# A change to a kernel

A Trainium2 kernel in Tile. Each change is traced through the code before it is run; then its result is given, and at the end why.

## The inputs

From the reference program:

~~~python
D_MODEL = 1024
BATCH = 1
SEQ = 256
DEPTH = 2
N_HEADS = 16
HEAD_DIM = 64
ATTN_DIM = N_HEADS * HEAD_DIM
ROT_DIM = HEAD_DIM // 4
ROPE_THETA = 500000.0
D_FF = 2816
FFN_RESIDUAL_WEIGHT = 0.5
N_A_LAYERS = DEPTH // 2
N_B_LAYERS = DEPTH - N_A_LAYERS
DILATION_PAIRS = ((128, 1), (512, 4), (2048, 16))
MOBA_BLOCK = 256
MOBA_TOPK = 3
MOBA_Q_CHUNK = 32
RMS_EPS = 1e-6
kernel_name = 'hybrid_dilated_moba_yoco'
_drawn_inputs = setup_inputs
def setup_inputs(seed: int = 0) -> dict:
    key = jax.random.key(seed)
    ks = jax.random.split(key, 18)
    f32 = jnp.float32
    def w(k, shape, fan_in):
        return jax.random.normal(k, shape, f32) * (fan_in ** -0.5)
    def gain(k, shape):
        return 1.0 + 0.02 * jax.random.normal(k, shape, f32)
    return {
        'x': jax.random.normal(ks[0], (BATCH, SEQ, D_MODEL), f32),
        'ffn1_norm': gain(ks[1], (DEPTH, D_MODEL)),
        'ffn1_w_gate': w(ks[2], (DEPTH, D_MODEL, D_FF), D_MODEL),
        'ffn1_w_up': w(ks[3], (DEPTH, D_MODEL, D_FF), D_MODEL),
        'ffn1_w_down': w(ks[4], (DEPTH, D_FF, D_MODEL), D_FF),
        'mix_norm': gain(ks[5], (DEPTH, D_MODEL)),
        'ffn2_norm': gain(ks[6], (DEPTH, D_MODEL)),
        'ffn2_w_gate': w(ks[7], (DEPTH, D_MODEL, D_FF), D_MODEL),
        'ffn2_w_up': w(ks[8], (DEPTH, D_MODEL, D_FF), D_MODEL),
        'ffn2_w_down': w(ks[9], (DEPTH, D_FF, D_MODEL), D_FF),
        'a_w_qkv': w(ks[10], (N_A_LAYERS, D_MODEL, 3 * ATTN_DIM), D_MODEL),
        'a_w_o': w(ks[11], (N_A_LAYERS, ATTN_DIM, D_MODEL), ATTN_DIM),
        'kv_norm': gain(ks[12], (D_MODEL,)),
        'kv_w': w(ks[13], (D_MODEL, 2 * ATTN_DIM), D_MODEL),
        'b_w_q': w(ks[14], (N_B_LAYERS, D_MODEL, ATTN_DIM), D_MODEL),
        'b_w_o': w(ks[15], (N_B_LAYERS, ATTN_DIM, D_MODEL), ATTN_DIM),
        'final_norm': gain(ks[16], (D_MODEL,)),
    }
def setup_inputs(seed=0):
    import zlib
    import numpy as np
    out = dict(_drawn_inputs(seed))
    spreads = {}
    factors = {'ffn1_norm': 4.464,
     'mix_norm': 6.527,
     'ffn2_norm': 5.076,
     'kv_norm': 8.0,
     'final_norm': 2.859}
    for name, (base, spread) in spreads.items():
        noise = np.random.default_rng([zlib.crc32(name.encode()), seed]).standard_normal(out[name].shape)
        drawn = base * np.exp(spread * noise) if base else spread * noise
        out[name] = __import__('jax').numpy.asarray(drawn.astype(out[name].dtype))
    for name, factor in factors.items():
        out[name] = (out[name] * factor).astype(out[name].dtype)
    return out
~~~

## The kernel

This version passes the check below. Parts that the changes do not touch are left out, as marked.

~~~python
from contextlib import ExitStack
import numpy as np
import concourse.bass as bass
import concourse.tile as tile
from concourse import mybir
from concourse.masks import make_identity
from concourse._compat import with_exitstack
F32 = mybir.dt.float32
F32R = mybir.dt.float32r
AF = mybir.ActivationFunctionType
ALU = mybir.AluOpType
P = 128
S = 256
NT = S // P
D = 1024
KD = D // P
F = 2816
KF = F // P
H = 16
DH = 64
HG = 4
NG = H // HG
ROT = 16
HALF = ROT // 2
FAST = (2, 4, 6, 7)
Q = 32
LEAD = 4
EPS = 1e-6
SCALE = DH ** -0.5
BIG = 1e30
GAINS = [("ffn1_norm", 0), ("mix_norm", 0), ("ffn2_norm", 0), ("kv_norm", None),
         ("ffn1_norm", 1), ("mix_norm", 1), ("ffn2_norm", 1)]
LAST_O = ("o", H // 2 - 1)
GX = len(GAINS) * KD
def shape_constants():
    inv = np.float32(500000.0) ** (-np.arange(HALF, dtype=np.float32) / np.float32(HALF))
    ang = np.arange(S, dtype=np.float32)[:, None] * inv.astype(np.float32)[None, :]
    cos, sin = np.cos(ang).astype(np.float32), np.sin(ang).astype(np.float32)
    rot = np.zeros((NT, P, 2, ROT), np.float32)
    for t in range(NT):
        c, s = cos[t * P:(t + 1) * P], sin[t * P:(t + 1) * P]
        rot[t, :, 0] = np.concatenate([c, c], axis=1)
        rot[t, :, 1] = np.concatenate([-s, s], axis=1)
    diff = np.arange(S)[:, None] - np.arange(S)[None, :]
    causal = diff >= 0
    count = np.zeros((S, S), np.float32)
    for window, dil in ((128, 1), (512, 4), (2048, 16)):
        count += causal & (diff <= window) & (diff % dil == 0)
    masks = np.zeros((2, P, 3 * P), np.float32)
    for i, c in enumerate((count, causal.astype(np.float32))):
        with np.errstate(divide="ignore"):
            m = np.where(c > 0, np.log(np.maximum(c, 1)) / SCALE, -BIG).astype(np.float32)
        masks[i, :, :P] = m[:P, :P]
        masks[i, :, P:] = m[P:]
    return rot, masks
@with_exitstack
def trunk(ctx: ExitStack, tc: tile.TileContext, a: dict, out: bass.AP):
    nc = tc.nc
    PS = bass.MemoryType.PSUM
    const = ctx.enter_context(tc.tile_pool(name="const", bufs=1))
    rawp = ctx.enter_context(tc.tile_pool(name="rawp", bufs=4))
    wp = ctx.enter_context(tc.tile_pool(name="wp", bufs=8))
    xp = ctx.enter_context(tc.tile_pool(name="xp", bufs=1))
    ap_ = ctx.enter_context(tc.tile_pool(name="ap", bufs=22))
    ep = ctx.enter_context(tc.tile_pool(name="ep", bufs=5))
    pp = ctx.enter_context(tc.tile_pool(name="pp", bufs=2))
    sp = ctx.enter_context(tc.tile_pool(name="sp", bufs=4))
    accp = ctx.enter_context(tc.tile_pool(name="accp", bufs=5, space=PS))
    trp = ctx.enter_context(tc.tile_pool(name="trp", bufs=3, space=PS))
    def atile(shape, dt=F32, name="a"):
        return ap_.tile(shape, dt, tag="a", name=name)
    def acc(name):
        return accp.tile([P, 512], F32, tag="acc", name=name)
    def flat(ap):
        return ap.rearrange("p c n -> p (c n)")
    def parts_of(hi, lo, src, scale=1.0, later=None):
        def rest():
            if isinstance(scale, float):
                return first, nc.vector.tensor_sub(lo, src, hi.bitcast(F32))
            return first, nc.vector.scalar_tensor_tensor(lo, src, scale, hi.bitcast(F32), op0=ALU.mult, op1=ALU.subtract)
        first = nc.scalar.activation(hi, src, AF.Copy, scale=scale)
        (later or (lambda call: call()))(rest)
    def etile(name, dt=F32):
        return ep.tile([P, S], dt, tag="e", name=name)
    def trt(name):
        return trp.tile([P, 512], F32, tag="tr", name=name)
    both = const.tile([P, GX + KD * S], F32, name="gains_hT")
    gT, hT = both[:, :GX], both[:, GX:].rearrange("p (k s) -> p k s", s=S)
    def load_x(engine, k, end):
        cols = slice(GX + k * S if k else 0, GX + end * S)
        engine.dma_start(both[:, cols], a["gains_xT"][:, cols])
    early = rawp.tile([P, 2, 2, 512], F32, tag="raw", name="raw_0")
    for i, n in enumerate(("gate", "up")):
        nc.scalar.dma_start(early[:, 0, i, :S], a[f"ffn1_w_{n}"][0][:P, :S])
    load_x(nc.scalar, 1, 2)
    BF16 = mybir.dt.bfloat16
    fill = nc.const_aps.tensor(1.0, [P, 512], BF16)
    busy = trt("busy")
    for i in range(9):
        nc.tensor.matmul(busy, fill[:, :P], fill, start=True, stop=True)
    mean = const.tile([P, 1], F32, name="mean")
    nc.vector.memset(mean, 1.0 / D)
    expo = const.tile([P, 1], F32, name="expo")
    nc.vector.memset(expo, -0.5)
    def table(func, after):
        scrap = sp.tile([P, 1], F32, tag="scrap", name="scrap")
        nc.scalar.activation(scrap, after, func, scale=0.0)
    table(AF.Silu, expo)
    ident = const.tile([P, P], F32, name="ident")
    make_identity(nc, ident)
    blocks_mean = const.tile([P, P], F32, name="blocks_mean")
    same = const.tile([P, Q], F32, name="same")
    nc.gpsimd.tensor_tensor(same, ident[:, :Q], ident[:, Q:2 * Q], op=ALU.add)
    for b in range(2, P // Q):
        nc.gpsimd.tensor_tensor(same, same, ident[:, b * Q:(b + 1) * Q], op=ALU.add)
    nc.gpsimd.tensor_scalar(blocks_mean.rearrange("p (b i) -> p b i", i=Q),
                            same.rearrange("p (o i) -> p o i", o=1).to_broadcast([P, P // Q, Q]), 1.0 / D, None,
                            op0=ALU.mult)
    rot = const.tile([P, NT, 2, ROT], F32, name="rot")
    masks = const.tile([P, 2, 3 * P], F32, name="masks")
    gfin = const.tile([P, D], F32, name="gfin")
    def late_constants():
        nc.sync.dma_start(rot, a["rot"].rearrange("t p c n -> p t c n"))
        nc.sync.dma_start(masks, a["masks"].rearrange("i p n -> p i n"))
        nc.sync.dma_start(gfin, a["final_norm"].rearrange("(o d) -> o d", o=1).to_broadcast([P, D]))
    marks = {}
    def queued(p):
        stack = ExitStack()
        for ins in marks.get(p, ()):
            stack.enter_context(tc.issue_after(ins.ins))
        return stack
    def unit(name, k, n, srcs, behind=()):
        raw = rawp.tile([P, k, n], F32, tag="raw", name=f"raw_{name}")
        for dst, src in srcs:
            nc.sync.dma_start(raw if dst is None else raw[:, :, dst], src)
        pieces = []
        behind = iter(behind)
        for j in range(0, k, 1024 // n):
            kk = min(1024 // n, k - j)
            wh = wp.tile([P, kk, n], F32R, tag="wh", name=f"wh_{name}_{j}")
            wl = wp.tile([P, kk, n], F32R, tag="wl", name=f"wl_{name}_{j}")
            r = raw[:, j:j + kk, :]
            with queued(next(behind, None)):
                nc.scalar.activation(wh, r, AF.Copy)
                nc.vector.tensor_sub(wl, r, wh.bitcast(F32))
            for i in range(kk):
                pieces.append((wh[:, i, :], wl[:, i, :]))
        return pieces
    def rows(w, k0, k, c0, n):
        return w[k0 * P:(k0 + k) * P, c0:c0 + n].rearrange("(k p) n -> p k n", p=P)
    def product(accs, xh, xl, ws, first, last):
        for ac, (wh, wl) in zip(accs, ws):
            nc.tensor.matmul(ac, xh, wh, start=first, stop=False)
        for ac, (wh, wl) in zip(accs, ws):
            nc.tensor.matmul(ac, xh, wl, start=False, stop=False)
        for ac, (wh, wl) in zip(accs, ws):
            nc.tensor.matmul(ac, xl, wh, start=False, stop=last)
    def products_t(acs, wss, xs, first, last, between=None):
        for ac, ws in zip(acs, wss):
            for i, ((wh, wl), x) in enumerate(zip(ws, xs)):
                nc.tensor.matmul(ac, wh, flat(x), start=first and i == 0, stop=False)
            if between is not None:
                between()
                between = None
        for ac, ws in zip(acs, wss):
            for i, ((wh, wl), x) in enumerate(zip(ws, xs)):
                nc.tensor.matmul(ac[:, :S], wl, x[:, 0, :], start=False, stop=last and i == len(ws) - 1)
    def gain(k, gi, name, tag="x"):
        x = xp.tile([P, 2, S], F32R, tag=f"{tag}{k}", name=f"x_{name}_{k}")
        g = gT[:, gi * KD + k:gi * KD + k + 1]
        parts_of(x[:, 0, :], x[:, 1, :], hT[:, k, :], g)
        return x
    def by_token(xs):
        return [lambda k, t=t: tuple(xs[k][:, i, t * P:(t + 1) * P] for i in range(2)) for t in range(NT)]
    class Norm:
        def __init__(self, gi, name):
            self.gi, self.name, self.x, self.late, self.col, self.row = gi, name, [], [], None, None
        def block(self, k):
            self.scale(k)
            self.square(k)
        def scale(self, k):
            self.x.append(gain(k, self.gi, self.name))
        def square(self, k):
            if k == 0:
                self.ss = sp.tile([P, S], F32, tag="ss", name=f"ss_{self.name}", bufs=1)
                nc.scalar.activation(self.ss, hT[:, k, :], AF.Square)
            else:
                sq = etile(f"sq_{self.name}_{k}")
                nc.scalar.activation(sq, hT[:, k, :], AF.Square)
                nc.gpsimd.tensor_tensor(self.ss, self.ss, sq, op=ALU.add)
        def two_squares(self, k):
            sq = atile([P, 2, S], name=f"sq_{self.name}_{k}")
            nc.scalar.activation(sq, hT[:, k:k + 2, :], AF.Square)
            if k:
                nc.vector.tensor_add(self.two, self.two, sq)
            else:
                self.two = sq
            if k == KD - 2:
                self.ss = sp.tile([P, S], F32, tag="ss", name=f"ss_{self.name}", bufs=1)
                nc.vector.tensor_add(self.ss, self.two[:, 0], self.two[:, 1])
        def finish(self):
            ps = trt(f"col_{self.name}")
            for t in range(NT):
                nc.tensor.matmul(ps[:, t:t + 1], self.ss[:, t * P:(t + 1) * P], mean, start=True, stop=True)
            v = sp.tile([P, NT], F32, tag="var", name=f"v_{self.name}")
            marks[self.name] = [nc.vector.tensor_scalar_add(v, ps[:, :NT], EPS)]
            r = sp.tile([P, NT], F32, tag="rms", name=f"c_{self.name}")
            nc.gpsimd.tensor_tensor(r, v, expo.to_broadcast([P, NT]), op=ALU.pow)
            self.col = [r[:, t:t + 1] for t in range(NT)]
        def fold(self):
            turned = etile(f"t_{self.name}")
            nc.vector.transpose(turned, self.ss)
            self.part = sp.tile([P, S // Q], F32, tag="part", name=f"part_{self.name}")
            nc.vector.tensor_reduce(self.part, turned.rearrange("p (c j) -> p c j", j=Q), axis=mybir.AxisListType.X,
                                    op=ALU.add)
        def gather(self):
            ps = trt(f"row_{self.name}")[:, :S // Q]
            nc.tensor.matmul(ps, blocks_mean, self.part, start=True, stop=True)
            v = sp.tile([P, S // Q], F32, tag="vars", name=f"w_{self.name}")
            marks[self.name] = [nc.vector.tensor_scalar_add(v, ps, EPS)]
            self.root = sp.tile([P, S // Q], F32, tag="root", name=f"d_{self.name}")
            nc.gpsimd.tensor_tensor(self.root, v, expo.to_broadcast([P, S // Q]), op=ALU.pow)
        def total(self):
            def small(n):
                return sp.tile([P, S // Q], F32, tag="small", name=f"{n}_{self.name}", bufs=6)
            half, pair, quarter, all_, self.var = [small(n) for n in ("half", "pair", "quarter", "all", "w")]
            for to, of in ((0, 1), (1, 0)):
                nc.scalar.activation(half[to * DH:(to + 1) * DH], self.part[of * DH:(of + 1) * DH], AF.Copy)
            nc.vector.tensor_add(pair, self.part, half)
            for to in range(P // Q):
                of = to ^ 1
                nc.scalar.activation(quarter[to * Q:(to + 1) * Q], pair[of * Q:(of + 1) * Q], AF.Copy)
            nc.vector.tensor_add(all_, pair, quarter)
            marks[self.name] = [nc.vector.tensor_scalar(self.var, all_, 1.0 / D, EPS, op0=ALU.mult, op1=ALU.add)]
        def rooted(self):
            self.root = sp.tile([P, S // Q], F32, tag="root", name=f"d_{self.name}")
            nc.gpsimd.tensor_tensor(self.root, self.var, expo.to_broadcast([P, S // Q]), op=ALU.pow)
        def columns(self):
            r = sp.tile([P, NT], F32, tag="rms", name=f"c_{self.name}")
            for b in range(P // Q):
                own = slice(b * Q, (b + 1) * Q)
                nc.gpsimd.tensor_copy(r[own], self.root[own, b::P // Q])
            self.col = [r[:, t:t + 1] for t in range(NT)]
        def no_product(self, column):
            self.fold()
            self.total()
            self.rooted()
            if column:
                self.columns()
        def spread(self):
            self.row = sp.tile([P, S], F32, tag="row", name=f"r_{self.name}", bufs=1)
            nc.vector.transpose(self.row.rearrange("p (c j) -> p c j", j=Q),
                                self.root.rearrange("p (c o) -> p c o", o=1).to_broadcast([P, S // Q, Q]))
        def xs(self):
            return by_token(self.x)
    class Agenda:
        def __init__(self):
            self.now, self.calls = 0.0, []
        def after(self, wait, call, *args):
            self.calls.append((self.now + wait, call, args))
            self.calls.sort(key=lambda c: c[0])
        def soon(self, call):
            self.after(0.7, call)
        def run_next(self):
            at, call, args = self.calls.pop(0)
            self.now = max(self.now, at)
            call(*args)
        def run(self, steps):
            for cost in steps:
                if cost is None:
                    self.run_next()
                    continue
                self.now += cost
                while self.calls and self.calls[0][0] <= self.now:
                    self.run_next()
    class Pieces:
        def __init__(self, specs):
            self.specs, self.raws, self.parts, self.rest, self.behind = specs, [], [], [], None
        def load(self, u):
            while len(self.raws) <= min(u, len(self.specs) - 1):
                name, k, n, srcs = self.specs[len(self.raws)]
                raw = rawp.tile([P, k, n], F32, tag="raw", name=f"raw_{name}")
                for dst, src in srcs:
                    nc.sync.dma_start(raw if dst is None else raw[:, :, dst], src)
                self.raws.append(raw)
        def split(self, i):
            end = 2 * len(self.specs)
            while len(self.parts) <= min(i, end - 1):
# ... lines 289 to 294 left out
                wh, wl = [wp.tile([P, k, n], F32R, tag=tag, name=f"{tag}_{name}_{j}") for tag in ("wh", "wl")]
                nc.scalar.activation(wh, raw, AF.Copy)
                self.parts.append([(wh[:, r, :], wl[:, r, :]) for r in range(k)])
                self.rest.append(lambda wl=wl, raw=raw, wh=wh: nc.vector.tensor_sub(wl, raw, wh.bitcast(F32)))
                with queued(self.behind):
                    while len(self.rest) > (m < end - 1):
                        self.rest.pop(0)()
        def __getitem__(self, i):
            return self.get(i)
        def get(self, i, lead=LEAD):
            self.split(i + lead)
            return self.parts[i]
    def joined(ac, name, s=None):
        s = etile(f"j_{name}") if s is None else s
        nc.scalar.activation(s, ac[:, S:], AF.Copy)
        nc.vector.tensor_add(s, ac[:, :S], s)
        return s
    def quarter_sums(x, hi, lo, name):
        q = atile([P, 4, P], name=f"q_{name}")
        x = x.rearrange("p a (t n) -> p (a t) n", n=P)
        nc.vector.tensor_sub(q[:, :2], x[:, 0::3], x[:, 1:2].to_broadcast([P, 2, P]))
        nc.vector.tensor_add(q[:, 2], q[:, 1], x[:, 0])
        nc.vector.tensor_sub(q[:, 3], x[:, 2], q[:, 2])
        rest = []
        parts_of(hi, lo, flat(q), later=rest.append)
        return rest
    def ffn_blocks(name, wg, wu, norm, first=None, beside=(), sums=None, queue=(), columns=False):
        blocks, pairs, rest = [], {}, []
        def weights(f, n):
            j = 2 * f + 2 * (n == "u")
            return unit(f"{name}_{n}{f}", KD, S, [(None, rows(wu if n == "u" else wg, 0, KD, f * P, S))], queue[j:j + 2])
        def both(f, pair):
            acs = [acc(f"{name}_{n}{f}") for n in "gu"]
            cols = slice(f % 2 * P, (f % 2 + 1) * P)
            products_t(acs, [[(wh[:, cols], wl[:, cols]) for wh, wl in w] for w in pair], norm.x, True, True)
            return acs
        def close(f, gate, up, g=None, u=None):
            g = joined(gate, f"{name}_g{f}") if g is None else g
            nc.vector.tensor_mul(g, g, norm.row)
            nc.scalar.activation(g, g, AF.Silu)
            u = joined(up, f"{name}_u{f}") if u is None else u
            nc.gpsimd.tensor_tensor(u, u, norm.row, op=ALU.mult)
            pair = f // 2
            if sums is not None and pair in sums:
                if f % 2 == 0:
                    pairs[pair] = atile([P, 2, S], name=f"act2_{name}_{f}")
                prod = pairs[pair][:, f % 2]
            else:
                prod = g
            nc.vector.tensor_mul(prod, g, u)
            x = atile([P, 2, S], F32R, name=f"act_{name}_{f}")
            parts_of(x[:, 0], x[:, 1], prod)
            while rest:
                rest.pop(0)()
            if prod is not g and f % 2:
                rest.extend(quarter_sums(pairs.pop(pair), *sums[pair], f"{name}_{f}"))
            blocks.append(x)
        done = []
        def close_all():
            if done and norm.row is None:
                norm.spread()
            for i, (f, *args) in enumerate(done[2:], 2):
                if len(args) == 2:
                    done[i] = early_joined(f, args)
            for args in done[:2]:
                close(*args)
            del done[:2]
        def early_joined(f, acs):
            return (f, *acs, *[joined(ac, f"{name}_{n}{f}", atile([P, 2, S], name=f"j_{name}_{n}{f}")[:, 0])
                               for n, ac in zip("gu", acs)])
        def opening():
            acs = [[(trt if 2 * i + j < 3 else acc)(f"{name}_{n}{i}") for j, n in enumerate("gu")] for i in range(4)]
            parts = []
            def split(raw, k, cols=slice(0, 512), by=2):
                wh, wl = parts[k]
                for i in range(0, 2, by):
                    nc.scalar.activation(wh[:, i:i + by, cols], raw[:, i:i + by, cols], AF.Copy)
                nc.vector.tensor_sub(wl[:, :, cols], raw[:, :, cols], wh[:, :, cols].bitcast(F32))
            def step(fs, *ks):
                sums = [(i, n) for i in fs for n in range(2)]
                wss = [[(wh[:, n, i * P:(i + 1) * P], wl[:, n, i * P:(i + 1) * P]) for wh, wl in parts[ks[0]:ks[-1] + 1]]
                       for i, n in sums]
                products_t([acs[i][n] for i, n in sums], wss, norm.x[ks[0]:ks[-1] + 1], ks[0] == 0, ks[-1] == KD - 1,
                           norm.gather if fs[0] == 3 else None)
            for k in range(KD):
                if k % 2 == 0:
                    raws = rawp.tile([P, 2, 2, 512], F32, tag="raw", name=f"raw_{k}") if k else early
                raw = raws[:, k % 2]
                parts.append([wp.tile([P, 2, 512], F32R, tag=tag, name=f"{tag}_0_{k}") for tag in ("wh", "wl")])
                first(k)
                if k == 0:
                    for i, w in enumerate((wg, wu)):
                        nc.sync.dma_start(raw[:, i, S:], w[:P, S:512])
                    split(raw, 0, slice(0, S), 1)
                    split(raw, 0, slice(S, 512))
                else:
                    for i, w in enumerate((wg, wu)):
                        nc.sync.dma_start(raw[:, i], w[k * P:(k + 1) * P, :512])
                    split(raw, k, by=1 if k == 1 else 2)
                if k >= KD // 2:
                    norm.two_squares(2 * k - KD)
                    if k == KD - 1:
                        norm.fold()
                if k == 0:
                    step((0, 1), k)
                    step((2, 3), k)
                elif k < KD - 2:
                    step(range(4), k)
            for i in range(4):
                step((i,), KD - 2, KD - 1)
                done.append(early_joined(i, acs[i]))
        if first is not None:
            opening()
        for f in range(4 if first is not None else 0, KF, 2):
            ws = [weights(f, n) for n in "gu"]
            if f == 0:
                acs = [[(trt if i and n == "u" else acc)(f"{name}_{n}{i}") for n in "gu"] for i in range(2)]
                for k, pair in enumerate(zip(*ws)):
                    for i in range(2):
                        for ac, (wh, wl) in zip(acs[i], pair):
                            cols = slice(i * P, (i + 1) * P)
                            products_t([ac], [[(wh[:, cols], wl[:, cols])]], norm.x[k:k + 1], k == 0, k == KD - 1)
                    while norm.late:
                        norm.late.pop(0)()
                    if k == KD - 3:
                        norm.no_product(columns)
                done += [(i, *acs[i]) for i in range(2)]
                continue
            pair = ws
# ... lines 424 to 432 left out
    def left_sums(homes):
        sums = {}
        for i, home in zip(FAST, homes):
            if home == "qkh":
                parts = ap_.tile([P, 2, 512], F32R, tag=home, name=f"left_{i}", bufs=2)
                sums[i] = (parts[:, 0], parts[:, 1])
            elif home == "pT":
                sums[i] = tuple(pp.tile([P, 512], F32R, tag=home, name=f"left_{i}_{j}") for j in range(2))
            else:
                sums[i] = tuple(xp.tile([P, 512], F32R, tag=f"{home[:2]}{int(home[2]) + j}", name=f"left_{i}_{j}")
                                for j in range(2))
        return sums
    def ffn(name, layer, which, norm, after, first=None, beside=(), homes=("kx4", "kx6", "qkh", "qkh"), queue=(), columns=False):
        wg, wu, wd = (a[f"ffn{which}_w_{n}"][layer] for n in ("gate", "up", "down"))
        sums = left_sums(homes)
        blocks = ffn_blocks(name, wg, wu, norm, first, beside, sums, queue, columns)
        if which == 1:
            table(AF.Exp, blocks[-1][:, 0, 0:1].bitcast(F32))
        down(f"{name}_d", wd, blocks, sums, after)
    def quartered(name, w, acts, sums, weight, collected, tail=2):
# ... lines 453 to 455 left out
        begun = set()
        def add(n, ac, x, ws, last=False):
            product([ac], *x, [ws], n not in begun, last)
            begun.add(n)
        def split(n, *srcs):
            k = sum(src.shape[1] for src in srcs)
            wh, wl = [wp.tile([P, k, 512], F32R, tag=tag, name=f"{tag}_{name}_{n}") for tag in ("wh", "wl")]
            at = 0
            for src in srcs:
                part = slice(at, at + src.shape[1])
                nc.scalar.activation(wh[:, part], src, AF.Copy)
                nc.vector.tensor_sub(wl[:, part], src, wh[:, part].bitcast(F32))
                at = part.stop
            return [(wh[:, i, :], wl[:, i, :]) for i in range(k)]
        def load(i):
            raw = rawp.tile([P, 4, 512], F32, tag="raw", name=f"raw_{name}_{i}")
# ... lines 472 to 475 left out
            ac = ap_.tile([P, 2, 512], F32, tag="qkl", name=f"sum_{name}_{i}ac", bufs=2)
            b, d = [xp.tile([P, 1, 512], F32, tag=f"x{n + j}", name=f"sum_{name}_{i}{'bd'[j]}") for j in range(2)]
# ... lines 478 to 485 left out
        def fast(i, ws):
            b11, b21, b22, ta, tc, tb, td = ws
            l7, l5, l6, l3 = [tuple(v[:, j * P:(j + 1) * P] for v in sums[i]) for j in range(4)]
            x = [[blocks[t][2 * i + k] for k in range(2)] for t in range(NT)]
            last = i == max(sums)
            for n, ac, left, right in (("1", m1, x[0][0], b11), ("11", c11, x[0][1], b21), ("12", c12, l3, b22),
                                       ("5", m5, l5, ta), ("7", m7, l7, tc), ("6", m6, l6, tb),
                                       ("21", c21, x[1][1], td)):
                add(n, ac, left, right, last and len(n) == 1)
        def collect():
            a, b, c, d = [atile([P, 512], name=f"co_{name}_{n}") for n in "abcd"]
            nc.scalar.activation(a, m1, AF.Copy, scale=weight)
            nc.vector.scalar_tensor_tensor(b, m6, weight, a, op0=ALU.mult, op1=ALU.subtract)
            nc.vector.scalar_tensor_tensor(c, m7, weight, b, op0=ALU.mult, op1=ALU.subtract)
            nc.vector.scalar_tensor_tensor(b, m5, -weight, b, op0=ALU.mult, op1=ALU.add)
            nc.vector.scalar_tensor_tensor(d, m5, -weight, c, op0=ALU.mult, op1=ALU.subtract)
            return [[a, b], [c, d]]
# ... lines 503 to 520 left out
        def close(t, c, cols=slice(0, 512), ac=None, between=None):
            n = quarters[t][c][0] if ac is None else "end"
            whole = quarters[t][c][1] if ac is None else ac
            to = whole[:, :cols.stop - cols.start]
            for j, (k, ws) in enumerate(held):
                add(n, to, blocks[t][k], tuple(v[:, cols] for v in ws[c]), k == KF - 1)
                if between is not None and j == len(held) - 2:
                    between()
            return whole
        return close
    def down(name, w, acts, sums, norm):
        outs = []
        close = quartered(name, w, acts, sums, 0.5, outs.extend)
        def turn(c, half):
            tr = trt(f"dt_{name}_{c}_{half}")
            for i in range(2):
                for t in range(NT):
                    at = i * S + t * P
                    nc.tensor.transpose(tr[:, at:at + P], outs[t][c][:, (2 * half + i) * P:(2 * half + i + 1) * P], ident)
            d = 4 * c + 2 * half
            h = hT[:, d:d + 2, :]
            nc.vector.tensor_add(h, tr.rearrange("p (k s) -> p k s", s=S), h)
            for i in range(2):
                norm.block(d + i)
        def turn_first():
            for half in range(2):
                turn(0, half)
# ... lines 548 to 551 left out
        norm.late += [lambda half=half: turn(1, half) for half in range(2)]
    def down_last(name, w, acts, sums, h, weight, part, after):
        def collected(shared):
            for t in range(NT):
                for c in range(2):
                    (nc.vector if t else nc.gpsimd).tensor_tensor(h[t][c], h[t][c], shared[t][c], op=ALU.add)
        close = quartered(name, w, acts, sums, weight, collected)
        for t in range(NT):
# ... lines 560 to 569 left out
            after(t)
    def out_t(name, pieces, base, blocks, norm, queue, tail=3):
        accs = [acc(f"ot_{name}_{i}") for i in range(KD // 2)]
        def step(i, k, ws):
            wh, wl = ws
            for j in range(2):
                d = slice((2 * i + j) * P, (2 * i + j + 1) * P)
                ac = accs[i][:, j * S:(j + 1) * S]
                hi, lo = blocks[k][:, 0, :], blocks[k][:, 1, :]
                nc.tensor.matmul(ac, wh[:, d], hi, start=k == 0 and j == 0, stop=False)
                nc.tensor.matmul(ac, wh[:, d], lo, start=False, stop=False)
                nc.tensor.matmul(ac, wl[:, d], hi, start=False, stop=k == KD - 1 and j == 1)
# ... lines 582 to 592 left out
        for i in range(KD // 2):
            for k, ws in held:
                step(i, k, ws)
            for j in range(2):
                d = 2 * i + j
                nc.vector.tensor_add(hT[:, d, :], accs[i][:, j * S:(j + 1) * S], hT[:, d, :])
                norm.scale(d)
        for d in range(KD):
            norm.square(d)
    def rotate(v, t, name):
        n = v.shape[1]
        cs = rot[:, t, 0:1, :].to_broadcast([P, n, ROT])
        sn = rot[:, t, 1:2, :].to_broadcast([P, n, ROT])
        ta = sp.tile([P, n, ROT], F32, tag="rota", name=f"ra_{name}", bufs=2)
        tb = sp.tile([P, n, ROT], F32, tag="rotb", name=f"rb_{name}", bufs=2)
        nc.vector.tensor_mul(ta, v[:, :, :ROT], cs)
        nc.vector.tensor_mul(tb[:, :, :HALF], v[:, :, HALF:ROT], sn[:, :, :HALF])
        nc.vector.tensor_mul(tb[:, :, HALF:], v[:, :, :HALF], sn[:, :, HALF:])
        nc.vector.tensor_add(v[:, :, :ROT], ta, tb)
    def attention(agenda, operands, mask, name, blocks):
        segs = [slice(t * P, t * P + (t + 1) * P) for t in range(NT)]
        owns = [slice(i * DH, (i + 1) * DH) for i in range(2)]
        sms, pTs = {}, {}
        def scores(p):
            g, b = divmod(p, HG // 2)
            (hi, lo), _ = operands(g)
            ps = [trt(f"s_{name}{p}_{i}") for i in range(2)]
            for t, seg in reversed(list(enumerate(segs))):
                for n, (q, k) in enumerate(((hi, hi), (hi, lo), (lo, hi))):
                    for i, own in enumerate(owns):
                        nc.tensor.matmul(ps[i][:, seg], q[own, b, t, :],
                                         k[own, 2 + b].rearrange("p t n -> p (t n)")[:, :(t + 1) * P],
                                         start=n == 0, stop=n == 2)
            nm = sp.tile([P, 2, NT], F32, tag="nm", name=f"nm_{name}{p}")
            ls = sp.tile([P, 2, NT], F32, tag="ls", name=f"ls_{name}{p}")
            for i in range(2):
                sm = sms[p, i] = atile([P, 3 * P], name=f"sm_{name}{p}_{i}")
                for t, seg in reversed(list(enumerate(segs))):
                    nc.vector.tensor_tensor_reduce(sm[:, seg], ps[i][:, seg], mask[:, seg], scale=-SCALE, scalar=3e38,
                                                   op0=ALU.add, op1=ALU.min, accum_out=nm[:, i, t:t + 1])
                agenda.after(0.7 + 0.7 * i, soften, sm, nm[:, i], ls[:, i])
        def soften(sm, nm, ls):
            for t, seg in enumerate(segs):
                nc.scalar.activation(sm[:, seg], sm[:, seg], AF.Exp, bias=nm[:, t:t + 1], scale=-1.0,
                                     accum_out=ls[:, t:t + 1])
            agenda.after(1.3, scale, sm, ls)
        def scale(sm, ls):
            nc.vector.reciprocal(ls, ls)
            for t, seg in enumerate(segs):
                nc.gpsimd.tensor_scalar(sm[:, seg], sm[:, seg], ls[:, t:t + 1], None, op0=ALU.mult)
        def turn(p, i):
            tr = trt(f"pt_{name}{p}_{i}")[:, :3 * P]
            for n in range(3):
                nc.tensor.transpose(tr[:, n * P:(n + 1) * P], sms[p, i][:, n * P:(n + 1) * P], ident)
            pT = pTs[p, i] = pp.tile([P, 2, 3 * P], F32R, tag="pT", name=f"pT_{name}{p}_{i}")
            hi = nc.scalar.activation(pT[:, 0], tr, AF.Copy)
            def rest():
                marks[p] = [hi, nc.vector.tensor_sub(pT[:, 1], tr, pT[:, 0].bitcast(F32))]
            agenda.soon(rest)
        def values(p):
            g, b = divmod(p, HG // 2)
            po = acc(f"po_{name}{p}")
            s = etile(f"o_{name}{p}")
            vs = operands(g)[1]
            acs = [po[:, i * S:(i + 1) * S] for i in range(2)]
            for i, ac in enumerate(acs):
                pT = pTs[p, i]
                v0, v1 = [flat(v[:, 2 * b + i]) for v in vs]
                for n in range(2):
                    nc.tensor.matmul(ac, v0, pT[:, n, :S], start=n == 0, stop=False)
                for n in range(2):
                    nc.tensor.matmul(ac[:, P:], v1, pT[:, n, S:], start=False, stop=n == 1)
            for own, ac in zip(owns, acs):
                nc.scalar.activation(s[own], ac[DH:], AF.Copy)
            agenda.soon(lambda: close(p, s, acs))
        def close(p, s, acs):
            for own, ac in zip(owns, acs):
                nc.vector.tensor_add(s[own], ac[:DH], s[own])
            x = atile([P, 2, S], F32R, name=f"oT_{name}{p}")
            def split():
                parts_of(x[:, 0], x[:, 1], s, later=lambda low: agenda.soon(lambda: marks.update({("o", p): low()})))
            agenda.soon(split)
            agenda.after(1.5, arrived, x)
        def arrived(x):
            blocks.append(x)
            if len(blocks) == KD:
                table(AF.Silu, x[:, 0, 0:1].bitcast(F32))
        return scores, turn, values
    def mixer(name, segs, plan, wo, mask, after, queue={}):
        n = HG * DH
        blocks, heads, qks, vss = [], {}, {}, {}
        specs = []
        for i, (norm, x, parts) in enumerate(segs):
            ends = [0]
            for part in parts:
                ends.append(ends[-1] + part[3])
            for k0 in range(0, KD, 4):
                specs.append((f"{''.join(part[0] for part in parts)}{name}{i}_{k0}", 4, ends[-1],
                              [(slice(at, at + c), rows(w, k0, 4, c0, c)) for at, (_, w, c0, c, _) in zip(ends, parts)]))
        base = 2 * len(specs)
        specs += [(f"{name}o_{u}", 2, D, [(None, rows(wo, 2 * u, 2, 0, D))]) for u in range(KD // 2)]
        pieces = Pieces(specs)
        agenda = Agenda()
        def column(norm):
            if norm is segs[0][0]:
                norm.finish()
            else:
                norm.no_product(True)
            pieces.behind = norm.name
        for norm in {id(norm): norm for norm, _, _ in segs}.values():
            for i in range(len(norm.late)):
                agenda.after(1.5 + 0.5 * i, lambda norm=norm: norm.late.pop(0)())
            if norm.col is None:
                agenda.after(8.7 if norm is segs[0][0] else 14.0, column, norm)
        scores, turn, values = attention(agenda, lambda g: (qks[g], vss.get(g)), mask, name, blocks)
        def turns(p):
            for i in range(2):
                turn(p, i)
        def turn_in(g, t):
            if t == 0:
                qks[g] = [ap_.tile([P, 4, NT, P], F32R, tag=f"qk{i}", name=f"qk{i}_{name}{g}", bufs=2) for i in "hl"]
            tr = trt(f"qt_{name}{g}_{t}")
            for i, kind in enumerate("qk"):
                s = heads[kind, g, t].rearrange("p a b -> p (a b)")
                for k in range(2):
# ... lines 718 to 720 left out
            if t == NT - 1:
                for wait, step, p in plan[g]:
                    agenda.after(wait, {"s": scores, "t": turns, "v": values}[step], p)
        def evacuate(i, t, r, ac, parts):
            at, turned = 0, []
            wide = sum(c for kind, _, _, c, _ in parts if kind != "v")
            if wide:
                rt = atile([P, wide // DH, DH], name=f"rt_{name}{i}_{t}")
                nc.scalar.activation(flat(rt), ac[:, :wide], AF.Copy, scale=r)
                agenda.soon(lambda: rotate(rt, t, f"{name}{i}_{t}"))
            for kind, _, _, c, first in parts:
                for j in range(c // n):
                    src = ac[:, at:at + n]
                    if kind == "v":
                        v = atile([P, HG, 2, DH], F32R, name=f"vs_{name}{first + j}_{t}")
                        vss.setdefault(first + j, []).append(v)
                        parts_of(v[:, :, 0], v[:, :, 1], src.rearrange("p (j d) -> p j d", d=DH), r, later=agenda.soon)
                    else:
                        heads[kind, first + j, t] = rt[:, at // DH:at // DH + HG]
                        turned.append(first + j)
                    at += n
            for g in sorted(set(turned)):
                if ("q", g, t) in heads and ("k", g, t) in heads:
                    agenda.after(4.4 - 0.8 * t if i == 0 else 3.2, turn_in, g, t)
        def projections():
            for i, (norm, x, parts) in enumerate(segs):
                acs = [acc(f"{''.join(part[0] for part in parts)}_{name}{i}_{t}") for t in range(NT)]
                for k0 in range(0, KD, 4):
                    for t in range(NT):
                        for k in range(k0, k0 + 4):
                            w = pieces[4 * i + k // 2][k % 2]
                            product([acs[t]], *x[t](k), [w], k == 0, k == KD - 1)
                            yield 0.68
                        if k0 + 4 == KD:
                            agenda.after(0.6 if norm.col is None else 0.0,
                                         lambda t=t, i=i, norm=norm, ac=acs[t], parts=parts:
                                         evacuate(i, t, norm.col[t], ac, parts))
        agenda.run(projections())
        agenda.run(out_t(f"{name}o", pieces, base, blocks, after, queue))
    def first(k):
        if k % 2 == 0:
            load_x(nc.sync, k, k + 2 if k else 1)
        n0.scale(k)
    n0, n1, n2 = Norm(0, "n0"), Norm(1, "n1"), Norm(2, "n2")
    n3, n5, n6 = Norm(4, "n3"), Norm(5, "n5"), Norm(6, "n6")
    ffn("f10", 0, 1, n0, n1, first)
    late_constants()
    xs = n1.xs()
    w, n = a["a_w_qkv"][0], HG * DH
    qk = [(n1, xs, [("q", w, g * n, n, g), ("k", w, H * DH + g * n, n, g)]) for g in range(NG)]
    v = [(n1, xs, [("v", w, 2 * H * DH + g * n, 2 * n, g)]) for g in (0, 2)]
    def steps(g, *at):
        return [(wait, step, 2 * g + i) for wait, step, i in zip(at, "sstvtv", (0, 1, 0, 0, 1, 1))]
    def ending(at, apart=2.6):
        return [(at + apart * i + wait, step, 4 + i) for i in range(4) for wait, step in ((0.0, "t"), (2.3, "v"))]
    mixer("a", [qk[0], v[0], qk[1], qk[2], qk[3], v[1]],
          [steps(0, 3.0, 8.0, 11.0, 14.5, 16.5, 19.3), steps(1, 3.0, 8.0, 11.0, 13.8, 16.5, 19.3), steps(2, 4.0, 9.2),
           steps(3, 2.4, 5.4) + ending(8.4)],
          a["a_w_o"][0], masks[:, 0, :], n2, {3: 4, 4: 5})
    ffn("f20", 0, 2, n2, n3, queue=(6, 7) + (LAST_O,) * 6)
    kx = []
    ffn("f11", 1, 1, n3, n5, homes=("qkh", "qkh", "pT"), beside=[lambda k=k: kx.append(gain(k, 3, "kx", "kx")) for k in range(KD)],
        columns=True)
    xkv, xq = by_token(kx), n5.xs()
    wq, wkv = a["b_w_q"][0], a["kv_w"]
    kv = [(n3, xkv, [("k", wkv, g * n, n, g), ("v", wkv, H * DH + g * n, n, g)]) for g in range(2)]
    q = [(n5, xq, [("q", wq, g * n, 2 * n, g)]) for g in (0, 2)]
    k2, v2 = [(n3, xkv, [(kind, wkv, c0 + 2 * n, 2 * n, 2)]) for kind, c0 in (("k", 0), ("v", H * DH))]
    mixer("b", [kv[0], q[0], kv[1], k2, q[1], v2],
          [steps(0, 3.0, 8.0, 11.0, 13.8, 17.0, 19.8), steps(1, 4.0, 9.8, 12.4, 15.2, 17.9, 20.7), [],
           steps(2, 2.2, 4.3) + steps(3, 6.4, 8.5) + ending(10.9, 2.45)],
          a["b_w_o"][0], masks[:, 1, :], n6)
    sums = left_sums(("kx4", "kx6", "qkh", "qkh"))
    h = [[xp.tile([P, 512], F32, tag=f"kx{2 * t + c}", name=f"h_{t}_{c}") for c in range(2)] for t in range(NT)]
    def turn_h(t, c):
        tr = trt(f"h_{t}_{c}")
        for k in range(4):
            nc.tensor.transpose(tr[:, k * P:(k + 1) * P], hT[:, 4 * c + k, t * P:(t + 1) * P], ident)
        nc.scalar.activation(h[t][c], tr, AF.Copy)
    turns = [lambda t=t, c=c: turn_h(t, c) for t in range(NT) for c in range(2)]
    blocks = ffn_blocks("f21", a["ffn2_w_gate"][1], a["ffn2_w_up"][1], n6, beside=[lambda: None] + turns, sums=sums,
                        queue=(4, 5, 6, 7) + (LAST_O,) * 4)
    parts = [[], []]
    outs = [[None, None] for t in range(NT)]
    def finish_part(t, cols, last=False):
        n = cols.stop - cols.start
        part = sp.tile([P, 1], F32, tag="ssqf", name=f"ssq_{t}_{cols.start}", bufs=5)
        junk = atile([P, 512], name=f"sq_{t}_{cols.start}")[:, :n]
        c, o = divmod(cols.start, 512)
        src = h[t][c][:, o:o + n]
        if last:
# ... lines 812 to 820 left out
    def total(t):
        v = sp.tile([P, 1], F32, tag="varf", name=f"var_{t}")
        nc.gpsimd.tensor_scalar(v, parts[t][0], parts[t][1], EPS, op0=ALU.add, op1=ALU.add)
        for part in parts[t][2:]:
            nc.gpsimd.tensor_tensor(v, v, part, op=ALU.add)
        return v
    def finish(t):
        v = total(t) if len(parts[t]) > 1 else parts[t][0]
        r = sp.tile([P, 1], F32, tag="rmsf", name=f"rms_{t}")
        nc.gpsimd.tensor_tensor(r, v, expo, op=ALU.pow)
        first, own, rest, left = outs[t][1][:, :S], outs[t][0][:, :384], outs[t][1][:, S:], outs[t][0][:, 384:]
        nc.scalar.activation(own, own, AF.Copy, scale=r)
        for part in (first, left, rest):
            nc.vector.tensor_scalar_mul(part, part, r)
        for engine, part, c0 in ((nc.sync, first, 512), (nc.scalar, outs[t][0], 0), (nc.sync, rest, 512 + S)):
            engine.dma_start(out[0, t * P:(t + 1) * P, c0:c0 + part.shape[-1]], part)
    down_last("f21_d", a["ffn2_w_down"][1], blocks, sums, h, 0.5, finish_part, finish)
_INS = ["ffn1_w_gate", "ffn1_w_up", "ffn1_w_down", "ffn2_w_gate", "ffn2_w_up", "ffn2_w_down",
        "a_w_qkv", "a_w_o", "kv_w", "b_w_q", "b_w_o", "final_norm"]
def kernel(**inputs):
# ... lines 841 to 843 left out
    rot, masks = shape_constants()
# ... lines 845 to 850 left out
    for name, v in [(n, inputs[n]) for n in _INS] + [("gains_xT", gains_xT), ("rot", rot), ("masks", masks)]:
        v = np.ascontiguousarray(v)
        arrays[f"in_{name}_dram"] = v
        args[name] = nc.dram_tensor(f"in_{name}_dram", v.shape, mybir.dt.from_np(v.dtype), kind="ExternalInput").ap()
    out = nc.dram_tensor("out_0_dram", (1, S, D), F32, kind="ExternalOutput").ap()
# ... lines 856 to 860 left out
~~~

## The check

Each version is built for the chip and then run in the instruction-level simulator with its race detector on. The run must end, and the outputs must be finite and agree with the reference within bounds. A version can fail by a data race, a semaphore race, a deadlock, NaN or inf, wrong values, a read of memory that it has not written, or a refusal by the build. The simulator fills memory that was never written with NaN and refuses most reads of bytes that still belong to an earlier tile. Tile gives a tile its slot at its first write; tiles of one tag take their slots in the order in which the code first writes them, while other ready work may be reordered; a deadlock over slots is found when the kernel is built.

## Change 1, to the kernel above

~~~diff
--- before.py
+++ after.py
@@ -31,6 +31,7 @@
 GAINS = [("ffn1_norm", 0), ("mix_norm", 0), ("ffn2_norm", 0), ("kv_norm", None),
          ("ffn1_norm", 1), ("mix_norm", 1), ("ffn2_norm", 1)]
 LAST_O = ("o", H // 2 - 1)
+LOW = [("joined", i) for i in range(4)]
 GX = len(GAINS) * KD
 def shape_constants():
     inv = np.float32(500000.0) ** (-np.arange(HALF, dtype=np.float32) / np.float32(HALF))
@@ -140,8 +141,10 @@
             wh = wp.tile([P, kk, n], F32R, tag="wh", name=f"wh_{name}_{j}")
             wl = wp.tile([P, kk, n], F32R, tag="wl", name=f"wl_{name}_{j}")
             r = raw[:, j:j + kk, :]
-            with queued(next(behind, None)):
+            mark = next(behind, None)
+            with queued(None if mark in LOW else mark):
                 nc.scalar.activation(wh, r, AF.Copy)
+            with queued(mark):
                 nc.vector.tensor_sub(wl, r, wh.bitcast(F32))
             for i in range(kk):
                 pieces.append((wh[:, i, :], wl[:, i, :]))
@@ -307,7 +310,7 @@
     def joined(ac, name, s=None):
         s = etile(f"j_{name}") if s is None else s
         nc.scalar.activation(s, ac[:, S:], AF.Copy)
-        nc.vector.tensor_add(s, ac[:, :S], s)
+        marks["joined"] = [nc.vector.tensor_add(s, ac[:, :S], s)]
         return s
     def quarter_sums(x, hi, lo, name):
         q = atile([P, 4, P], name=f"q_{name}")
@@ -352,7 +355,8 @@
         done = []
         def close_all():
             if done and norm.row is None:
-                norm.spread()
+                with queued(None if first is None else LOW[3]):
+                    norm.spread()
             for i, (f, *args) in enumerate(done[2:], 2):
                 if len(args) == 2:
                     done[i] = early_joined(f, args)
@@ -403,6 +407,7 @@
             for i in range(4):
                 step((i,), KD - 2, KD - 1)
                 done.append(early_joined(i, acs[i]))
+                marks["joined", i] = marks["joined"]
         if first is not None:
             opening()
         for f in range(4 if first is not None else 0, KF, 2):
@@ -614,23 +619,32 @@
         owns = [slice(i * DH, (i + 1) * DH) for i in range(2)]
         sms, pTs = {}, {}
         def scores(p):
-            g, b = divmod(p, HG // 2)
+            g, own_ps, mine = p // (HG // 2), {}, [trt(f"s_{name}{p}_{i}") for i in range(3)]
             (hi, lo), _ = operands(g)
-            ps = [trt(f"s_{name}{p}_{i}") for i in range(2)]
-            for t, seg in reversed(list(enumerate(segs))):
+            runs = [[], []]
+            for i in range(2):
+                for t in ((1, 0), (0, 1))[i]:
+                    for b in range(HG // 2):
+                        bank, at = (mine[i], b * S) if t else (mine[2], (2 * i + b) * P)
+                        own_ps[b, i, t] = bank[:, at:at + (t + 1) * P]
+                        runs[i].append((b, t))
+            for step in zip(*runs):
                 for n, (q, k) in enumerate(((hi, hi), (hi, lo), (lo, hi))):
-                    for i, own in enumerate(owns):
-                        nc.tensor.matmul(ps[i][:, seg], q[own, b, t, :],
-                                         k[own, 2 + b].rearrange("p t n -> p (t n)")[:, :(t + 1) * P],
+                    for i, (b, t) in enumerate(step):
+                        nc.tensor.matmul(own_ps[b, i, t], q[owns[i], b, t, :],
+                                         k[owns[i], 2 + b].rearrange("p t n -> p (t n)")[:, :(t + 1) * P],
                                          start=n == 0, stop=n == 2)
-            nm = sp.tile([P, 2, NT], F32, tag="nm", name=f"nm_{name}{p}")
-            ls = sp.tile([P, 2, NT], F32, tag="ls", name=f"ls_{name}{p}")
-            for i in range(2):
-                sm = sms[p, i] = atile([P, 3 * P], name=f"sm_{name}{p}_{i}")
-                for t, seg in reversed(list(enumerate(segs))):
-                    nc.vector.tensor_tensor_reduce(sm[:, seg], ps[i][:, seg], mask[:, seg], scale=-SCALE, scalar=3e38,
-                                                   op0=ALU.add, op1=ALU.min, accum_out=nm[:, i, t:t + 1])
-                agenda.after(0.7 + 0.7 * i, soften, sm, nm[:, i], ls[:, i])
+            for b in range(HG // 2):
+                nm = sp.tile([P, 2, NT], F32, tag="nm", name=f"nm_{name}{p + b}")
+                ls = sp.tile([P, 2, NT], F32, tag="ls", name=f"ls_{name}{p + b}")
+                for i in range(2):
+                    sm = sms[p + b, i] = atile([P, 3 * P], name=f"sm_{name}{p + b}_{i}")
+                    for t in ((1, 0), (0, 1))[i]:
+                        seg = segs[t]
+                        nc.vector.tensor_tensor_reduce(sm[:, seg], own_ps[b, i, t], mask[:, seg], scale=-SCALE,
+                                                       scalar=3e38, op0=ALU.add, op1=ALU.min,
+                                                       accum_out=nm[:, i, t:t + 1])
+                    agenda.after(0.7 + 0.8 * (2 * b + i), soften, sm, nm[:, i], ls[:, i])
         def soften(sm, nm, ls):
             for t, seg in enumerate(segs):
                 nc.scalar.activation(sm[:, seg], sm[:, seg], AF.Exp, bias=nm[:, t:t + 1], scale=-1.0,
@@ -662,8 +676,11 @@
                     nc.tensor.matmul(ac, v0, pT[:, n, :S], start=n == 0, stop=False)
                 for n in range(2):
                     nc.tensor.matmul(ac[:, P:], v1, pT[:, n, S:], start=False, stop=n == 1)
-            for own, ac in zip(owns, acs):
-                nc.scalar.activation(s[own], ac[DH:], AF.Copy)
+            for i, (own, ac) in enumerate(zip(owns, acs)):
+                if i and p == H // 2 - 1:
+                    nc.vector.tensor_copy(s[own], ac[DH:])
+                else:
+                    nc.scalar.activation(s[own], ac[DH:], AF.Copy)
             agenda.soon(lambda: close(p, s, acs))
         def close(p, s, acs):
             for own, ac in zip(owns, acs):
@@ -763,19 +780,19 @@
         n0.scale(k)
     n0, n1, n2 = Norm(0, "n0"), Norm(1, "n1"), Norm(2, "n2")
     n3, n5, n6 = Norm(4, "n3"), Norm(5, "n5"), Norm(6, "n6")
-    ffn("f10", 0, 1, n0, n1, first)
+    ffn("f10", 0, 1, n0, n1, first, queue=(None,) * 10 + (LOW[2], LOW[3]))
     late_constants()
     xs = n1.xs()
     w, n = a["a_w_qkv"][0], HG * DH
     qk = [(n1, xs, [("q", w, g * n, n, g), ("k", w, H * DH + g * n, n, g)]) for g in range(NG)]
     v = [(n1, xs, [("v", w, 2 * H * DH + g * n, 2 * n, g)]) for g in (0, 2)]
     def steps(g, *at):
-        return [(wait, step, 2 * g + i) for wait, step, i in zip(at, "sstvtv", (0, 1, 0, 0, 1, 1))]
+        return [(wait, step, 2 * g + i) for wait, step, i in zip(at, "stvtv", (0, 0, 0, 1, 1))]
     def ending(at, apart=2.6):
         return [(at + apart * i + wait, step, 4 + i) for i in range(4) for wait, step in ((0.0, "t"), (2.3, "v"))]
     mixer("a", [qk[0], v[0], qk[1], qk[2], qk[3], v[1]],
-          [steps(0, 3.0, 8.0, 11.0, 14.5, 16.5, 19.3), steps(1, 3.0, 8.0, 11.0, 13.8, 16.5, 19.3), steps(2, 4.0, 9.2),
-           steps(3, 2.4, 5.4) + ending(8.4)],
+          [steps(0, 3.0, 11.0, 14.5, 16.5, 19.3), steps(1, 3.0, 11.0, 13.8, 16.5, 19.3), steps(2, 6.8),
+           steps(3, 2.6) + ending(8.4)],
           a["a_w_o"][0], masks[:, 0, :], n2, {3: 4, 4: 5})
     ffn("f20", 0, 2, n2, n3, queue=(6, 7) + (LAST_O,) * 6)
     kx = []
@@ -787,9 +804,9 @@
     q = [(n5, xq, [("q", wq, g * n, 2 * n, g)]) for g in (0, 2)]
     k2, v2 = [(n3, xkv, [(kind, wkv, c0 + 2 * n, 2 * n, 2)]) for kind, c0 in (("k", 0), ("v", H * DH))]
     mixer("b", [kv[0], q[0], kv[1], k2, q[1], v2],
-          [steps(0, 3.0, 8.0, 11.0, 13.8, 17.0, 19.8), steps(1, 4.0, 9.8, 12.4, 15.2, 17.9, 20.7), [],
-           steps(2, 2.2, 4.3) + steps(3, 6.4, 8.5) + ending(10.9, 2.45)],
-          a["b_w_o"][0], masks[:, 1, :], n6)
+          [steps(0, 3.0, 11.0, 13.8, 16.0, 18.8), steps(1, 6.6, 13.4, 15.8, 18.3, 20.9), [],
+           steps(2, 2.2) + steps(3, 6.9) + ending(10.9, 2.45)],
+          a["b_w_o"][0], masks[:, 1, :], n6, {3: 4, 4: 5})
     sums = left_sums(("kx4", "kx6", "qkh", "qkh"))
     h = [[xp.tile([P, 512], F32, tag=f"kx{2 * t + c}", name=f"h_{t}_{c}") for c in range(2)] for t in range(NT)]
     def turn_h(t, c):
~~~

### Trace

1. Hunks, in order.
 - `LOW` adds four mark keys `("joined", 0..3)`.
 - `unit` queues the ScalarE copy and the VectorE subtraction in separate `queued` blocks.
 - `joined` records its add in `marks["joined"]`.
 - `close_all` wraps `norm.spread()` in `queued`, and `opening` stores `marks["joined", i]`.
 - `scores` handles both pairs of a group, with three `tr` banks, four `sm` tiles (tag `a`), and two `nm` and two `ls`.
 - `values` moves one PSUM copy to VectorE for the last pair.
 - `queue=` arguments, `steps` and waits change; mixer b gains `{3: 4, 4: 5}`.

2. Do the marks exist before use? `queue=(None,) * 10 + (LOW[2], LOW[3])`. The loop starts at f=4 after `opening()`. For "g", j=8 and the slice is (None, None). For "u", j=10 and the slice is (LOW[2], LOW[3]). `opening` wrote `marks["joined", i]` for i=0..3 before that. For f=6, j=12 gives an empty slice, so `next(behind, None)` is None. `mark in LOW` compares tuples, strings, ints or None, all of which Python allows. `marks.get(None, ())` is empty.

3. Can the new edges form a cycle? The subtraction waits behind the joined add of block 2 or 3. That add needs its accumulators, fed only by the opening's own pieces, and an `a` tile from `early_joined`. It is traced before the subtraction, so the edge runs forward. `spread` behind LOW[3] likewise follows an earlier add; its readers are the later `close` calls. Where `close_all` is called is left out, but `if done` requires an entry in `done`, and the printed opening traces all four joins before the f loop. For the other ffns `first is None`, so `queued(None)` adds nothing.

4. Indices in `scores`, p=0: g=0, b in 0,1. `mine[0]` holds i=0, t=1 at columns 0:256 and 256:512. `mine[1]` holds the same for i=1. `mine[2]` holds t=0 at 0:128, 128:256 (i=0) and 256:384, 384:512 (i=1). Every span is disjoint and each bank is exactly 512 fp32. p=2, 4, 6 give g=1, 2, 3. The key operand has (t+1)*128 columns, matching each output, and each mask `seg` is 128 or 256 wide.

5. Can a `start` clear an open group's bits? runs[0] is (0,1),(1,1),(0,0),(1,0); runs[1] is (0,0),(1,0),(0,1),(1,1). The steps therefore open bank pairs mine0+mine2, mine0+mine2, mine2+mine1, mine2+mine1. Two groups open together are always in different banks, and each finishes n=0,1,2 before its bank sees another `start`. The Trainium skill's PSUM page says that a start clears bits and not data, so finished columns survive.

6. Row tiles. Head i=0 contracts partitions 0-63 and i=1 partitions 64-127, so they are different row tiles, and `mine[2]` is written by both. The PSUM page says that different row tiles may not access one bank at the same time, and that it is up to software to ensure synchronization between them. The earlier code gave each half its own bank; this code does not.
 Boundary: step 2 ends with i=0, n=2 into mine0 (256 columns), then i=1, n=2 into mine2 (128 columns). Step 3 begins with i=0, n=0 into mine2. That last matmul uses row tile 0, which is still streaming the 256-column matmul. The i=1 matmul starts just after that one and is half as long. The TensorE page states that matmuls start and end in program order with a start spacing of about 4 ns between tiles. On those figures i=1 has streamed its 128 columns while row tile 0 is still at its 256, and the next i=0 write follows that. No overlap in time follows from the lengths, though no semaphore stands between them. Steps 3 and 4 put only i=0 into mine2. This remains the riskiest place.

7. VectorE readers of the three banks. All twelve pairs of matmuls are traced before the first `tensor_tensor_reduce`, and Tile makes each read wait on the bank's writers. Each reduce has one PSUM input (`own_ps`) and one SBUF input (`mask`), which is legal. `accum_out` goes to `nm[:, i, t:t + 1]`; both t are written before `soften` is scheduled.

8. `tr` slots: bufs=3 and one call takes all three. First writes come in the order mine0, mine2, mine1. Is a slot held by something that waits for these scores? `turn` and `turn_in` tiles are written and evacuated by earlier traced instructions, and `gather`/`finish` tiles likewise. None waits for these scores in the printed lines. Parts of `turn_in` are left out. The three slots serialise the work without a cycle.

9. Tag `a`, 22 slots. The late peak in mixer a is eight `sm` (pairs 4..7), four `oT`, four `v` for groups 2 and 3, and a few `rt`: under 22. Before the change those eight `sm` were also live together before `ending`. Early on, group 0 has four `sm` rather than two while few `oT` exist. `nm` and `ls` have four buffers: scores(4) and scores(6) use exactly four.

10. Does each call follow its producer? `soften` runs at 0.7 + 0.8*(2b+i), at most 3.1, and `scale` 1.3 later, at 4.4 plus rounding up to a 0.68 step twice. Mixer a group 3: s at 2.6, last scale near 7 to 8.4. Pair 4 turns at 8.4, and its scores came from group 2. Pair 6 turns at 13.6. Mixer b: scores(6) at 6.9, last scale near 11.3 to 12.7, pair 6 at 10.9+4.9=15.8. Group 0: s at 3.0, pair 0 at 11. Group 1 of b: s at 6.6, turn at 13.4. Each `sms[p, i]` therefore exists and is scaled before its transpose is traced.

11. `qk` tiles have two buffers. In mixer b groups 2 and 3 are turned in after `q[1]`, near 57, whereas scores(2) is traced near 42.5. Slots are released before they are wanted.

12. `nc.vector.tensor_copy(s[own], ac[DH:])` for p=7, i=1: PSUM partitions 64-127 to SBUF 64-127, fp32, legal for VectorE. `close` then reads `s` under Tile's dependencies.

13. Mixer b's `{3: 4, 4: 5}`: the use in `out_t` is partly left out. Keys 4 and 5 are set by `rest` of `turn`; mixer a passes the same dictionary. An older mark would only add an edge to an earlier instruction.

14. Weighing. Indices, bits, marks, slots and agenda order close. The one exposure is bank `mine[2]`, shared by two row tiles at the step 2 to 3 boundary; a bank conflict would be met first if a detector demanded more than in-order matmuls. The alternation `((1, 0), (0, 1))[i]` keeps concurrent writes in different banks, and the long matmul covers the short one. The forecast is a pass, with a data race as the main alternative.

Verdict before the run: it passes the check (chance of passing: 62 in 100).

### Result

The version failed with a data race.

~~~text
PsumBankConflict: PSUM bank conflict (core 0): PE WRITE(s_a0_2_2197) and the earlier PE WRITE(s_a0_2_2197) both use PSUM bank 7, partitions 0-31, and nothing orders them: the earlier instruction is PE instruction #1097 and engine PE is only synchronized with PE instructions through #1070. PSUM collision: two Tensor Engine matmuls from different row tiles (stationary operands at SBUF partitions 64 and 0, tiling mode 64x128) write the same PSUM bank quadrant (partitions 0-127 and 0-127) without ordering. The PE array runs different row tiles of one tiling mode concurrently; on trn2 this is NRT error 1004 (PSUM_COLLISION) at 4 or more fp32 columns per matmul and silently wrong sums at 1-2 columns.
Prior Instruction I-2209 :  PE Matmult out=[dt.float32@s_a0_2_2197_set+384:[[512, 128], [1, 128]]] in=[dt.float32r@qkh_a0_2144_set+66304:[[1024, 64], [1, 128]], dt.float32r@qkl_a0_2145_set+65792:[[1024, 64], [1, 128]]] start_tensor_calc=False stop_tensor_calc=True tile_size=(64, 128) tile_position=(64, 0) 
Current Instruction I-2210 :  PE Matmult out=[dt.float32@s_a0_2_2197_set:[[512, 128], [1, 128]]] in=[dt.float32r@qkh_a0_2144_set+512:[[1024, 64], [1, 128]], dt.float32r@qkh_a0_2144_set:[[1024, 64], [1, 128]]] start_tensor_calc=True stop_tensor_calc=False tile_size=(64, 128) tile_position=(0, 0) 
~~~

## Trying a fix

Step 6 of the trace found this place: the message's bank 7 is mine[2], I-2209 is head i=1 at row 64 in columns 384:512, and I-2210 is head i=0 at row 0 in columns 0:128. PE is synchronized only through #1070, short of #1097. A repair has to give each row tile its own bank; trp has only three slots, so the fourth comes from acc.

~~~diff
--- before.py
+++ after.py
@@ -620,5 +620,5 @@
         sms, pTs = {}, {}
         def scores(p):
-            g, own_ps, mine = p // (HG // 2), {}, [trt(f"s_{name}{p}_{i}") for i in range(3)]
+            g, own_ps, mine = p // (HG // 2), {}, [trt(f"s_{name}{p}_{i}") for i in range(3)] + [acc(f"s_{name}{p}_3")]
             (hi, lo), _ = operands(g)
             runs = [[], []]
@@ -626,5 +626,5 @@
                 for t in ((1, 0), (0, 1))[i]:
                     for b in range(HG // 2):
-                        bank, at = (mine[i], b * S) if t else (mine[2], (2 * i + b) * P)
+                        bank, at = (mine[i], b * S) if t else (mine[2 + i], b * P)
                         own_ps[b, i, t] = bank[:, at:at + (t + 1) * P]
                         runs[i].append((b, t))
~~~

Head 0 now writes only mine[0] and mine[2], head 1 only mine[1] and mine[3], so no bank sees two row tiles. PSUM stays at eight banks. The new risk is the five acc slots: projections hold two or three, a po one, and the late scores(6) of mixer b may meet the four accumulators of out_t, which makes exactly five. The reduces free the slot within the same call, so no cycle is expected; a hidden second fault remains possible. Chance of passing: 77 in 100.

The patched version passed the check.

The run confirms that a bank per row tile clears the conflict; the patched version was not run on a chip. The patch cures the fault and keeps both pairs of a group in one call. It gives up one of the five `acc` slots during `scores`. "A repair has to give each row tile its own bank" is too strong: a wait between the two matmuls would serve too. The four accumulators of `out_t` are printed, but what else holds an `acc` slot when `scores(6)` meets them rests on its left-out lines, so "exactly five" is not shown; the pass shows only that the slots suffice.

## Why change 1 failed

The deciding rule is on the Trainium skill's PSUM page: different row tiles may not write one bank at the same time, and software must order them. Disjoint columns do not help. Before the change `ps[i]` gave each head its own bank, so no bank received both row tiles within a call.

A chip is exposed too: the page measured error 1004 at four or more fp32 columns, and these write 128. Whether this very pair overlaps in time was not measured on a chip.

The trace in hindsight. Step 6 reached the exact pair and boundary, quoted the rule, then set it aside: "No overlap in time follows from the lengths, though no semaphore stands between them." It assumed that the 128-column matmul is finished while row tile 0 still streams 256 columns.

The TensorE page says that matmuls complete in program order, so I-2209 does not end before the longer matmul ahead of it. Streaming its columns earlier does not show that its PSUM writes are done when I-2210 starts. The printed `runs` order and `(mine[2], (2 * i + b) * P)` were enough to decide.

Step 14 repeats the error with "the long matmul covers the short one". Its claim that the alternation "keeps concurrent writes in different banks" holds only inside a step; at the step 2 to 3 boundary both row tiles write `mine[2]`. In the patched version it holds across steps as well. Step 5 is right about the `start` bits, but those do not decide a bank conflict.

Step 8 is wrong that every `turn` tile is evacuated by instructions traced earlier: `rest` also reads `tr`, and `agenda.soon(rest)` traces it later. The step needed the agenda times to see whether a `scores` call comes in between; what matters is that `rest` waits for none of these scores. This did not cause the failure.

To carry over. When matmuls with operands at different start partitions (0 and 64 here) are packed into one PSUM bank, walk the issue order for writes from different row tiles of one tiling mode to one 32-partition quadrant of that bank with nothing ordering them, whether or not they are adjacent. Demand a wait, an explicit drain or separate banks, since estimated matmul lengths order nothing.
